# A change to a kernel

A Trainium2 kernel in raw Bass. Each change is traced through the code before it is run; then its result is given, and at the end why.

## The inputs

From the reference program:

~~~python
D_MODEL = 1024
BATCH = 1
SEQ = 512
DEPTH = 1
HEAD_DIM = 64
D_ATTN = D_MODEL // 2
D_RWKV = D_MODEL - D_ATTN
D_MIX = D_ATTN + D_RWKV
N_ATTN_HEADS = D_ATTN // HEAD_DIM
N_RWKV_HEADS = D_RWKV // HEAD_DIM
DILATED_BRANCHES = ((128, 1), (512, 4), (2048, 16))
Q_BLOCK = 128
LORA_DECAY = 32
LORA_AAA = 32
LORA_MV = 32
LORA_GATE = 96
D_FF = 4 * D_MODEL
NORM_EPS = 1e-6
GN_EPS = 64e-5
N_SHIFT = 3 * D_RWKV + LORA_DECAY + LORA_AAA + LORA_GATE
N_COLS_FIRST = 3 * D_ATTN + N_SHIFT
N_COLS_REST = N_COLS_FIRST + LORA_MV
N_ATTN_HEADS_2 = 8
ATTN_WIDTH = N_ATTN_HEADS_2 * HEAD_DIM
POOL_WIDTH = D_MODEL - ATTN_WIDTH
POOL_WINDOWS = (2, 4, 8, 16)
N_POOL_GROUPS = len(POOL_WINDOWS)
POOL_GROUP = POOL_WIDTH // N_POOL_GROUPS
IN_WIDTH = 3 * ATTN_WIDTH + POOL_WIDTH
MOBA_BLOCK = 256
MOBA_TOPK = 3
QUERY_CHUNK = 32
D_FF_2 = 4 * D_MODEL
EPS = 1e-6
_drawn_inputs = setup_inputs
def setup_inputs(seed=0):
    out = dict(first_inputs(seed))
    for name, value in second_inputs(seed + 1).items():
        if name != "x":
            out[name + "_2"] = value
    return out
def setup_inputs(seed=0):
    import zlib
    import numpy as np
    out = dict(_drawn_inputs(seed))
    spreads = {}
    factors = {'decay_up': 4.921,
     'aaa_a0': 3.62,
     'gn_w': 3.133,
     'gn_b': 8.0,
     'norm_mix_2': 7.107,
     'pool_scale_2': 21.851,
     'norm_mlp_2': 19.055,
     'norm_final_2': 7.401}
    for name, (base, spread) in spreads.items():
        noise = np.random.default_rng([zlib.crc32(name.encode()), seed]).standard_normal(out[name].shape)
        drawn = base * np.exp(spread * noise) if base else spread * noise
        out[name] = __import__('jax').numpy.asarray(drawn.astype(out[name].dtype))
    for name, factor in factors.items():
        out[name] = (out[name] * factor).astype(out[name].dtype)
    return out
~~~

## The kernel

This version passes the check below. Parts that the changes do not touch are left out, as marked.

~~~python
from contextlib import ExitStack
import numpy as np
import concourse.bass as bass
from concourse import mybir
F32 = mybir.dt.float32
F32R = mybir.dt.float32r
I32 = mybir.dt.int32
ALU = mybir.AluOpType
ACT = mybir.ActivationFunctionType
AX = mybir.AxisListType.X
P = 128
S = 512
# ... lines 13 to 15 left out
H = 8
N = 64
HP = H // 2
# ... lines 19 to 22 left out
CH = 64
# ... lines 24 to 35 left out
    at = 0
# ... lines 37 to 44 left out
def program(nc, a, out):
    with ExitStack() as ctx:
# ... lines 47 to 54 left out
        with ExitStack() as s:
            r = held(s)
            Z1 = r("Z1", [P, 2, 2, S])
            first_KA = r("first_KA", [P, 2, HP, 2, CH])
# ... lines 59 to 62 left out
            r("w_raw_rest", [P, KT * GW - 4 * HP * CH - 10 * H])
# ... lines 64 to 91 left out
        with ExitStack() as s:
            r = held(s)
            LA, KA, KG, Vb, Rm = [], [], [], [], []
            for n in range(2):
                LA.append(r(f"LA{n}", [P, 2, HP, 2, CH]))
                KA.append(r(f"KA{n}", [P, 2, HP, 2, CH]))
            for n in range(2):
                KG.append(r(f"KG{n}", [P, H, 2 * N]))
                Vb.append(r(f"Vb{n}", [P, H, N]))
                Rm.append(r(f"Rm{n}", [P, H, CH]))
# ... lines 102 to 116 left out
        with ExitStack() as s:
            r = held(s)
            qkT = r("qkT", [P, 2 * HP, S])
            Vn = r("Vn", [P, TT, 512])
            krkv = r("krkv", [P, 4 * HP, S])
            bh = r("bh", [P, HP, S])
            dC = r("dC", [P, HP, S // CH])
            lmask = r("lmask", [P, 1 + len(LEVELS), CH])
            tri = r("tri", [P, 2, CH])
            identc = r("identc", [P, CH])
            with ExitStack() as s3:
                r3 = held(s3)
                zraw = r3("zraw", [P, 2, S + 1])
                lora_up = r3("lora_up", [P, 3, 512])
                xwa = r3("xwa", [P, S])
                xag = r3("xag", [P, S])
                starts = r3("starts", [P, S])
# ... lines 134 to 140 stand in the diff
                btb = r3("btb", [P, HP, P])
                ktn = r3("ktn", [P, H, N])
                btn = r3("btn", [P, H, N])
                ysq = r3("ysq", [P, H, N])
                var = r3("var", [P, H])
                yrs = r3("yrs", [P, H])
        with ExitStack() as s:
            r = held(s)
            r("below_masks", [P, 2 * HP * S])
            big_mask = r("big_mask", [P, 1 + len(LEVELS), P])
            big_tri = r("big_tri", [P, 2, P])
        with ExitStack() as s:
            r = held(s)
            r("below_attention", [P, 2 * HP * S + TT * 512])
            bias = r("bias", [P, H, S])
            m_hi = r("m_hi", [P, HP, S], F32R)
            m_lo = r("m_lo", [P, HP, S], F32R)
# ... lines 158 to 191 left out
        WU = tmp[:, 0:2, :].rearrange("q a (h n) -> q (a h) n", n=2 * N)
        Mt = tmp[:, 2:4, :].rearrange("q s (h n) -> q s h n", n=CH)
        Tm, Qm = (hsq[:, n, :].rearrange("q (h n) -> q h n", n=CH) for n in range(2))
        yc = rstd[:, :].rearrange("q (h n) -> q h n", n=N)
        first_LA = hn_odd[:, :].rearrange("q (e p a t) -> q e p a t", e=2, p=HP, a=2)
        LA = [first_LA, LA[1], LA[0], LA[1]]
        KA = [first_KA, KA[1], KA[0], KA[1]]
        Rm = [rstd[:, :].rearrange("q (h t) -> q h t", t=CH), Rm[1], Rm[0], Rm[1]]
        ps = ctx.enter_context(nc.psum_tensor("ps", [P, 8, S], F32))
        kap, rkv = krkv[:, 0:HP, :], krkv[:, HP:4 * HP, :]
        rk, vy = rkv[:, 0:2 * HP, :], rkv[:, 2 * HP:3 * HP, :]
        kr = krkv[:, 0:2 * HP, :].rearrange("q (a p) t -> q p a t", a=2)
        names = (
            "consts_built", "eps_built", "row_loaded", "gain_spread", "page_loaded", "page_turned", "par_ready", "lora_loaded", "wpool_loaded",
            "gain_loaded", "part_squared", "pre_ready", "sd_ready", "x_rows_ready", "hn_ready", "rows_turned", "slot_free",
            "yg_ready", "hhi_ready", "third_hi", "third_lo",
            "hlo_ready", "w_hi_ready", "w_lo_ready", "mm_done", "tile_evacuated", "shifted", "squared", "square_f32",
            "lora_act", "lora_hi", "lora_lo", "lora_mm", "lora_evacuated", "kk_sq", "kk_ss", "kk_norm",
            "cum_ready", "lx_ready", "decays_ready", "kk_ready", "prep_pool",
            "bonus_in", "bonus_sum", "prep_done", "gates_folded", "scaled", "la_done", "la_masked", "ka_done", "ka_masked",
            "v_turned", "v_ready", "kap_turned", "kap_ready", "kt_turned", "kt_ready", "bt_turned", "bt_ready",
            "gv_done", "gv_ready", "r0_ready", "t_ready", "m_ready", "q_done", "q_ready", "dt_done",
            "r_turned", "r_final", "wu_done", "wu_ready", "f_done", "f_ready", "yt_done", "yt_ready", "x_done", "s_ready",
            "y_local", "y_done", "yc_ready", "ysq_ready", "var_ready", "yrs_ready", "yn_ready", "yn_turned", "y_scaled", "y_ready",
            "bias_built", "p_scaled", "s_done", "max_ready", "p_ready", "p_turned", "pt_ready",
            "pv_done", "o1_ready", "o_sd", "o_scaled", "o_turned", "mix_f32", "window_ready", "pooled",
            "wb_hi", "wb_lo", "half_hi", "half_lo", "d_hi", "s_sum", "u_ready", "c_added", "a_ready", "t_sum", "t_pool", "t_hi", "t_lo",
            "last_added", "last_square", "last_inverse", "last_rows", "out_ready", "stored",
        )
        sm = {n: sem(n) for n in names}
        w_in = [sem("w_in_even"), sem("w_in_odd")]
        x_in = [sem(f"x_in{c}") for c in range(TT)]
        blk = ctx.enter_context(nc.Block())
        def at(value, i=None, per=0):
            return value if i is None else i * per + value
        def cols(name, i=0, n=1):
            base = PAGE[name][0]
            if isinstance(i, int):
                return par[:, base + i:base + i + n]
            return par[:, bass.ds(i + base, n)]
        def block(t, i):
            return t.rearrange("p h (b t) -> p h b t", t=P)[:, :, i, :]
        def four(x, n=4):
            return x.unsqueeze(1).broadcast_to([P, n, P])
# ... lines 236 to 279 left out
        def rows(c):
            return slice(c * P, (c + 1) * P)
        def cols_of(g):
            return slice(g * GW, (g + 1) * GW)
        def landed(g):
            twice = (G_IN2 + n for n, (kind, p) in enumerate(IN2) if kind == "qk")
            return 16 * (g // 2 + 1 + sum(t <= g and t % 2 == g % 2 for t in twice))
        def half_step(tick):
            for p, t in enumerate(PAIR_AT):
# ... lines 289 to 298 left out
        def _(sp):
            def load(g, src, i=None, per=0, n=GW):
                if not (i is None and g < 2):
                    sp.wait_ge(sm["w_lo_ready"], at(g - 1, i, per))
                sp.dma_start(w_raw[:, g % 2, :, 0:n], src.rearrange("(k p) n -> p k n", p=P))\
# ... lines 304 to 306 left out
            def load_gain(dst, src):
                sp.dma_start(dst, src.broadcast_to([P, D])).then_inc(sm["gain_loaded"], 16)
# ... lines 309 to 315 left out
            for name, (row, n) in PAGE.items():
                if name.startswith("mu"):
                    start = {"mu": 0, "mu_wa": 1536, "mu_ag": 1568}[name]
                    src = a["mu_shift"][0, start:start + n * P].rearrange("(k p) -> k p", p=P)
                elif name == "r_k":
                    src = a[name].rearrange("o h n -> (o h n)").rearrange("(k p) -> k p", p=P)
                else:
                    src = a[name][0].rearrange("(k p) -> k p", p=P)
                sp.dma_start(page[row:row + n, :], src).then_inc(sm["page_loaded"], 16)
# ... lines 325 to 327 left out
            for m, src, row in ((0, "decay_up", 0), (1, "aaa_up", 32), (2, "gate_up", 32)):
                lines = a[src].shape[1]
                sp.wait_ge(sm["consts_built"], 2)
                sp.dma_start(lora_up[row:row + lines, m, :], a[src][0]).then_inc(sm["lora_loaded"], 16)
# ... lines 332 to 355 left out
            sp.wait_ge(sm["wu_done"], NB)
# ... lines 357 to 373 left out
            for n, (kind, p) in enumerate(IN2):
# ... lines 375 to 377 left out
                else:
                    sp.wait_ge(sm["w_lo_ready"], g - 1)
                    for k in range(2):
                        columns = slice(k * 512 + p * P, k * 512 + (p + 1) * P)
                        sp.dma_start(w_raw[:, g % 2, :, k * P:(k + 1) * P], w2[:, columns].rearrange("(k q) n -> q k n", q=P))\
                            .then_inc(w_in[g % 2], 16)
            for n in range(4):
                g, half, columns = G_OUT2 + n, (n + 1) % 2, slice(n // 2 * 512, n // 2 * 512 + 512)
# ... lines 386 to 400 left out
        def _(pe):
# ... lines 402 to 431 left out
            def product_natural(g, tile, then):
                for c in range(2):
                    pe.wait_ge(sm["w_lo_ready"], g + c + 1)
                    for b in range(2):
                        t = tile + 2 * c + b
                        pe.wait_ge(sm["tile_evacuated"], t - 3)
                        for q in range(2):
                            o = ps[:, t % 4, q * GW:(q + 1) * GW]
                            tok = slice((2 * b + q) * P, (2 * b + q + 1) * P)
# ... lines 441 to 447 left out
            def row_product(o, tok, g, hb, hi, lo, first, last, own=True, ks=range(KT)):
                for k in ks:
                    whi, wlo = w_hi[:, g % 2, k, :], w_lo[:, g % 2, k, :]
                    mm(o, hi[:, hb + k, tok], whi, start=first and own and k == ks[0], stop=False, skip_group_check=True)
                    mm(o, hi[:, hb + k, tok], wlo, start=False, stop=False, skip_group_check=True)
                    m = mm(o, lo[:, hb + k, tok], whi, start=False, stop=last and k == ks[-1], skip_group_check=True)
# ... lines 454 to 487 left out
            def half_tokens(n, o, w, half):
                for k in range(KT):
                    if k % 4 == 0:
                        pe.wait_ge(sm["hlo_ready"], H_NORM[n] + 4 * half + 3 + k // 4)
                    tok = slice(2 * half * P, 2 * (half + 1) * P)
# ... lines 493 to 515 left out
            def seven_products(b, q, u):
                g, tile, n = group(b, q, u), tile_at(b, q, u), seventh(b, q, u)
                low, high = slice(0, 2 * P), slice(2 * P, 4 * P)
                rhs = ((h_hi[:, 0:KH, low], h_lo[:, 0:KH, low]), (h_hi[:, KH:KT, low], h_lo[:, KH:KT, low]),
                       (th[:, 1, :, :], tl[:, 1, :, :]), (th[:, 0, :, :], tl[:, 0, :, :]), (th[:, 2, :, :], tl[:, 2, :, :]),
                       (h_hi[:, KH:KT, high], h_lo[:, KH:KT, high]), (th[:, 3, :, :], tl[:, 3, :, :]))
                def one(x, r, begin):
                    hi, lo = rhs[x]
                    o = region(b, q, u, r)
                    for k in range(KH):
                        whi, wlo = blocks(block_hi, u, x)[:, k, :], blocks(block_lo, u, x)[:, k, :]
                        mm(o, whi, hi[:, k, :], start=begin and k == 0, stop=False, skip_group_check=True)
                        mm(o, whi, lo[:, k, :], start=False, stop=False, skip_group_check=True)
                        m = mm(o, wlo, hi[:, k, :], start=False, stop=k == KH - 1, skip_group_check=True)
# ... lines 530 to 611 left out
            def lora(p):
# ... lines 613 to 616 left out
                c = slice(p * P, (p + 1) * P)
                lows = (slice(0, 32), slice(32, 64), slice(0, P))
                for some in ((0, 1), (2,)):
                    for n, (w, x) in enumerate(((up_hi, xl_hi), (up_hi, xl_lo), (up_lo, xl_hi))):
# ... lines 621 to 625 left out
                mm(ps[:, 7, :], ones64[:, :], hsq[:, 0, :], start=True, stop=True).then_inc(sm["kk_ss"], 1)
            def bonus_sum(p):
                pe.wait_ge(sm["bonus_in"], p + 1)
                mm(ps[:, 6, :], ones64[:, :], tmp[:, 1, :], start=True, stop=True).then_inc(sm["bonus_sum"], 1)
            def after_tile(g, j):
                n = 2 * (g - G_RKV) + j
                if 2 <= n <= HP + 1:
                    lora(n - 2)
                if g in PREP_IN:
                    (norm_sum, bonus_sum)[j](PREP_IN.index(g))
            for n in range(10):
                g, tile = G_RKV + n, T_RKV + 2 * n
                product(g, tile, [(tile + j) % 4 for j in range(2)], 0, h_hi, h_lo, between=lambda: after_tile(g, 0))
                after_tile(g, 1)
            def after(name, count):
                if count > 0:
                    pe.wait_ge(sm[name], count)
# ... lines 643 to 650 stand in the diff
                for p in range(HP):
                    for e, c in ((0, 0), (1, 1), (0, 1), (1, 0)):
                        m = mm(ps[half[c], bank(i) + e, p * P:(p + 1) * P], src[half[e], p, tok(i, c)], kr[half[e], p, :, tok(i, c)],
                               start=True, stop=True)
                        if p == HP - 1 and c != e:
                            m.then_inc(sm[done], 1)
            def turn_values(i):
                for p in range(HP):
                    m = mm(ps[:, bank(i), p * P:(p + 1) * P].rearrange("q (e n) -> q e n", e=2), vy[:, p, i * P:(i + 1) * P],
                           centre[:, :].rearrange("q (e n) -> q e n", e=2), start=True, stop=True)
                m.then_inc(sm["v_turned"], 1)
                for p in range(HP):
                    m = nc.tensor.transpose(ps[:, bank(i) + 1, p * P:(p + 1) * P], kap[:, p, i * P:(i + 1) * P], ident[:, :])
                m.then_inc(sm["kap_turned"], 1)
            def turn_keys(i):
                pe.wait_ge(sm["scaled"], 2 * i + 2)
                for p in range(HP):
                    m = nc.tensor.transpose(ps[:, 2, p * P:(p + 1) * P], ktb[:, p, :], ident[:, :])
                m.then_inc(sm["kt_turned"], 1)
                for p in range(HP):
                    m = nc.tensor.transpose(ps[:, 3, p * P:(p + 1) * P], btb[:, p, :], ident[:, :])
                m.then_inc(sm["bt_turned"], 1)
            def key_values(i):
                pe.wait_ge(sm["ka_masked"], 2 * i + 2)
                pe.wait_ge(sm["v_ready"], i + 1)
                pe.wait_ge(sm["kap_ready"], i + 1)
                after("kt_ready", i)
                after("bt_ready", i)
                for pair in (same_first[0:2], same_first[2:4]):
                    for p in range(HP):
                        for c, e in pair:
                            m = mm(ps[half[c], 2 + e, p * N:(p + 1) * N], KA[i][half[c], e, p, 0, :],
                                   Vb[i % 2][half[c], e * HP + p, :], start=True, stop=True)
                m.then_inc(sm["gv_done"], 1)
            nl = len(LEVELS)
# ... lines 686 to 692 stand in the diff
                pe.wait_ge(sm["t_ready"], n + 1)
                for pair in tiles(l):
                    for p in range(HP):
                        for c, e in pair:
                            h = e * HP + p
                            m = mm(ps[half[other(l, c, e)], e, p * CH:(p + 1) * CH], Mt[half[c], n % 2, h, :], Tm[half[c], h, :],
                                   start=True, stop=True)
                m.then_inc(sm["q_done"], 1)
            def update(i, l):
                n = nl * i + l
                pe.wait_ge(sm["q_ready"], n + 1)
                if l == 0:
                    pe.wait_ge(sm["r0_ready"], i + 1)
                else:
                    pe.wait_ge(sm["r_turned"], (nl - 1) * i + l)
                for pair in tiles(l):
                    for p in range(HP):
                        for c, e in pair:
                            h, x = e * HP + p, half[other(l, c, e)]
                            q, rm = Qm[x, h, :], Rm[i][x, h, :]
                            o = ps[half[c], e, 256 + p * CH:256 + (p + 1) * CH]
                            if l < nl - 1:
                                m = mm(o, rm, q, start=True, stop=True)
                            else:
                                m = mm(o, q, rm, start=True, stop=True)
                m.then_inc(sm["dt_done"], 1)
# ... lines 719 to 740 stand in the diff
                               start=True, stop=True)
                m.then_inc(sm["yt_done"], 1)
            def grow(i, b):
                if b == 2:
                    pe.wait_ge(sm["yt_ready"], i + 1)
                for p in range(HP):
                    for c, e in ((0, 0), (1, 1), (0, 1), (1, 0)):
                        h = e * HP + p
                        mm(ps[half[e], b + c, p * N:(p + 1) * N], ktn[half[c], h, :], Vb[i % 2][half[c], h, :],
                           start=p == 0, stop=False, skip_group_check=True)
                for p in range(HP):
                    for c, e in ((0, 0), (1, 1), (0, 1), (1, 0)):
                        h = e * HP + p
                        mm(ps[half[e], b + c, p * N:(p + 1) * N], btn[half[c], h, :], WU[half[c], h, N:2 * N],
                           start=False, stop=False, skip_group_check=True)
# ... lines 756 to 776 stand in the diff
                if i + 1 < NB:
                    local_outputs(i, b)
# ... lines 779 to 785 stand in the diff
                pe.wait_ge(sm["yn_ready"], i + 1)
                for p in range(HP):
                    m = nc.tensor.transpose(ps[:, b, p * P:(p + 1) * P], yc[:, 2 * p:2 * p + 2, :].rearrange("q e n -> q (e n)"),
                                            ident[:, :])
                m.then_inc(sm["yn_turned"], 1)
            def scores(n):
                p, t = n // TT, n % TT
                after("max_ready", 2 * n)
                for e in range(2):
                    mm(ps[:, 4 + e, 0:(t + 1) * P], qkT[half[e], p, t * P:(t + 1) * P], qkT[half[e], HP + p, 0:(t + 1) * P],
                       start=True, stop=True).then_inc(sm["s_done"], 1)
            def turn_weights(m):
                n, e = m // 2, m % 2
                pe.wait_ge(sm["p_ready"], m + 1)
                after("pt_ready", m)
                for j in range(n % TT + 1):
                    k = nc.tensor.transpose(ps[:, 6, j * P:(j + 1) * P], Z1[:, n % 2, e, j * P:(j + 1) * P], ident[:, :])
                k.then_inc(sm["p_turned"], 1)
# ... lines 804 to 844 left out
            def beside(i, n):
# ... lines 846 to 864 left out
                if n == 7 and i + 1 < NB:
                    after("yc_ready", i)
# ... lines 867 to 888 left out
            for i in range(NB):
# ... lines 890 to 902 left out
                else:
                    pe.wait_ge(sm["yc_ready"], i)
# ... lines 905 to 1047 left out
        def _(act):
            af = nc.scalar.activation
            def split(g, i=None, per=0, n=GW):
# ... lines 1051 to 1053 left out
                af(w_hi[:, g % 2, :, 0:n], w_raw[:, g % 2, :, 0:n], ACT.Copy).then_inc(sm["w_hi_ready"], 1)
            def evacuate(g, j, tile, dst, i=None, per=0, func=ACT.Copy, scale=1.0, bank=None):
                act.wait_ge(sm["mm_done"], at(done(g) + j + 1, i, 2 * per))
                af(dst, ps[:, tile % 4 if bank is None else bank, :], func, scale=scale).then_inc(sm["tile_evacuated"], 1)
            def part(src, c, g):
                act.drain()
                af(hn[c % 2][:, 0:src.shape[-1]], src, ACT.Square, accum_out=ssq[:, c, g:g + 1]).then_inc(sm["part_squared"], 1)
# ... lines 1061 to 1071 left out
            def upper(n, c):
                for b in range(2):
                    act.wait_ge(sm["rows_turned"], 8 * n + 2 * c + b + 1)
                    af(h_hi[:, 4 * b:4 * b + 4, rows(c)], by_k(ps[:, 4 + 2 * (c % 2) + b, :]), ACT.Copy).then_inc(sm["hhi_ready"], 1)
            roots = [0]
            def split_half(g, j, first="half_hi"):
                columns = slice(j * P, (j + 1) * P)
                af(w_hi[:, g % 2, :, columns], w_raw[:, g % 2, :, columns], ACT.Copy)\
# ... lines 1080 to 1108 left out
            def block_upper(b, q, u, n, src, count=1):
                act.wait_ge(sm["mm_done"], block_free(b, q, u, n + count - 1))
                return af(blocks(block_hi, u, n, count), src, ACT.Copy)
# ... lines 1112 to 1115 left out
            def upper_sum(b, q, u, n):
                act.wait_ge(sm["s_sum"], 4 * seventh(b, q, u) + {SUM1: 1, SUM2: 2, SUM3: 3, SUM4: 4}[n])
                src = {SUM1: S1, SUM2: S2, SUM3: raw(group(b, q, u), 2), SUM4: S4}[n]
                block_upper(b, q, u, n, src).then_inc(sm["w_hi_ready" if n == SUM3 else "wb_hi"], 1)
# ... lines 1120 to 1123 left out
            def copied(b, q, u, step):
# ... lines 1125 to 1127 left out
                af(half_slot(b, q, u, j, n), region(b, q, u, 0), ACT.Copy).then_inc(sm["u_ready"], 1)
# ... lines 1129 to 1144 left out
            def upper_t(b, n):
                src, count = ((tf1[:, 1], 3), (tf1[:, 0], 2), (tf2[:, 0], 1), (tf2[:, 1], 2))[n]
# ... lines 1147 to 1150 left out
                af(th[:, (1, 0, 2, 3)[n]], src, ACT.Copy).then_inc(sm["t_hi"], 1)
            def down_upper(g, half):
                act.wait_ge(w_in[g % 2], landed(g))
                act.wait_ge(sm["mm_done"], done(g - 1) + 2 * half + 2)
                k = slice(KH * half, KH * (half + 1))
                m = af(w_hi[:, g % 2, k, :], w_raw[:, g % 2, k, :], ACT.Copy)
# ... lines 1157 to 1194 left out
            def ffn(b):
# ... lines 1196 to 1214 left out
                for q in range(4):
# ... lines 1216 to 1225 left out
                    for c in range(4 if q < 3 else 2):
# ... lines 1227 to 1232 left out
                        for j in range(2):
# ... lines 1234 to 1237 left out
                            elif q == 0 and b == 0:
                                act.wait_ge(sm["mm_done"], done(g + c) + j + 1)
                                af(yw[:, 2 * j:2 * j + 2, cols_of(c)], two(ps[:, (tile + 2 * c + j) % 4, :]), ACT.Copy)\
# ... lines 1241 to 1263 left out
            af(par[:, 0:PAGE_ROWS], ps[:, 3, 0:PAGE_ROWS], ACT.Copy).then_inc(sm["par_ready"], 1)
            for j in range(2):
                act.wait_ge(sm["mm_done"], j + 1)
                act.wait_ge(sm["consts_built"], 2)
                af(zraw[:, j, 1:S + 1], ps[:, j, :], ACT.Copy).then_inc(sm["tile_evacuated"], 1)
            act.wait_ge(sm["lora_loaded"], 48)
            af(up_hi[:, :, :], lora_up[:, :, :], ACT.Copy).then_inc(sm["lora_hi"], 1)
# ... lines 1271 to 1275 left out
            af(xl_hi[:, 0, :], xwa[:, :], ACT.Copy).then_inc(sm["lora_hi"], 1)
            af(xl_hi[:, 1, :], xag[:, :], ACT.Copy).then_inc(sm["lora_hi"], 1)
            def lora(p):
# ... lines 1279 to 1281 left out
                af(gT[:, p, :], ps[:, 6, :], ACT.Copy).then_inc(sm["lora_evacuated"], 1)
            def norm_square(p):
# ... lines 1284 to 1286 left out
                af(tmp[:, 0, :], rk[:, HP + p, :], ACT.Copy, scale=cols("k_k", p))
# ... lines 1288 to 1323 left out
            act.wait_ge(sm["prep_pool"], HP + 1)
            def pair(b, w):
                return ps[:, b:b + 2, 0:w]
            def turned_values(i):
                act.wait_ge(sm["v_turned"], i + 1)
                af(Vb[i % 2][:, :, :].rearrange("q (e p) n -> q p e n", e=2),
                   ps[:, 2 if i else 6, :].rearrange("q (p e n) -> q p e n", e=2, n=N), ACT.Copy).then_inc(sm["v_ready"], 1)
                act.wait_ge(sm["kap_turned"], i + 1)
                af(KG[i % 2][:, :, 0:N].rearrange("q (e p) n -> q p e n", e=2),
                   ps[:, 3 if i else 7, :].rearrange("q (p e n) -> q p e n", e=2, n=N), ACT.Copy).then_inc(sm["kap_ready"], 1)
            def turned_keys(i):
                act.wait_ge(sm["kt_turned"], i + 1)
                af(ktn[:, :, :].rearrange("q (e p) n -> q p e n", e=2),
                   ps[:, 2, :].rearrange("q (p e n) -> q p e n", e=2, n=N), ACT.Copy).then_inc(sm["kt_ready"], 1)
                act.wait_ge(sm["bt_turned"], i + 1)
                af(btn[:, :, :].rearrange("q (e p) n -> q p e n", e=2),
                   ps[:, 3, :].rearrange("q (p e n) -> q p e n", e=2, n=N), ACT.Copy).then_inc(sm["bt_ready"], 1)
            def key_values(i):
# ... lines 1342 to 1364 stand in the diff
                af(ysq[:, :, :], yc[:, :, :], ACT.Square, scale=N ** -0.5).then_inc(sm["ysq_ready"], 1)
            def weights(m):
                n, e = m // 2, m % 2
                w = (n % TT + 1) * P
                at_ = m // 8 * 8 + e * TT + n % TT
                act.wait_ge(sm["max_ready"], m + 1)
                af(Z1[:, n % 2, e, 0:w], Z1[:, n % 2, e, 0:w], ACT.Exp, bias=negmax1[:, m:m + 1], scale=-1.0,
                   accum_out=rowsum1[:, at_:at_ + 1]).then_inc(sm["p_ready"], 1)
            def turned_weights(m):
                w = (m // 2 % TT + 1) * P
                act.wait_ge(sm["p_turned"], m + 1)
                if m > 1:
                    act.wait_ge(sm["pv_done"], m - 1)
                af(PT1[:, m % 2, 0:w], ps[:, 6, 0:w], ACT.Copy).then_inc(sm["pt_ready"], 1)
            def mix_squares(t):
                act.wait_ge(sm["o1_ready"], HP)
                act.wait_ge(sm["pv_done"], 4 * H)
                for c in range(t, t + 2):
# ... lines 1383 to 1386 left out
            def upper_mix(c):
                af(h_hi[:, c, :], qkT[:, c, :], ACT.Copy).then_inc(sm["hhi_ready"], 1)
            def turned_mix(c):
                act.wait_ge(sm["o_turned"], c + 1)
                af(qkT[:, c, :], ps[:, 4 + c % 2, :], ACT.Copy, scale=cols("attn_out_gain", c)).then_inc(sm["mix_f32"], 1)
# ... lines 1392 to 1419 left out
            def natural_v(g, tile):
                for c in range(2):
                    split(g + c + 1)
                    for b in range(2):
# ... lines 1424 to 1427 left out
                        af(Vn[:, 2 * b:2 * b + 2, c * GW:(c + 1) * GW],
                           ps[:, (tile + 2 * c + b) % 4, :].rearrange("p (t n) -> p t n", t=2), ACT.Copy)\
# ... lines 1430 to 1432 left out
            for i in range(NB):
                for l in range(nl):
# ... lines 1435 to 1438 left out
                    dst, ready = (Tm, "t_ready") if l < nl - 1 else (Rm[i], "r_final")
                    af(dst[:, :, :].rearrange("q (e p) t -> q e (p t)", e=2), ps[:, 0:2, 256:512], ACT.Copy).then_inc(sm[ready], 1)
# ... lines 1441 to 1445 left out
            def upper_output(p, columns, blocks):
                act.wait_ge(sm["y_ready"], blocks)
                af(y_hi[:, p, columns], vy[:, p, columns], ACT.Copy).then_inc(sm["hhi_ready"], 1)
# ... lines 1449 to 1451 left out
            upper_output(slice(0, HP), slice(0, 2 * P), 2)
            upper_output(slice(0, HP), rows(2), 3)
# ... lines 1454 to 1464 left out
            def turned_weights2(m):
# ... lines 1466 to 1468 left out
                af(PT2[:, m % 2, 0:w], ps[:, 6, 0:w], ACT.Copy).then_inc(sm["pt_ready"], 1)
            def tick(n):
# ... lines 1471 to 1476 left out
                if n in (12, 20):
                    p = (n - 12) // 8
                    act.wait_ge(sm["pv_done"], 4 * H + TT * (p + 1))
                    af(qkT[:, p, :], ps[:, 7, :], ACT.Copy).then_inc(sm["mix_f32"], 1)
                if n in (33, 34):
                    act.wait_ge(sm["mm_done"], done(G_OUT2))
                    af(h_hi[:, n - 33, :], qkT[:, n - 33, :], ACT.Copy).then_inc(sm["hhi_ready"], 1)
                if n in (36, 44):
                    p = 2 + (n - 36) // 8
                    act.wait_ge(sm["pv_done"], 4 * H + TT * (p + 1))
                    af(h_hi[:, p, :], ps[:, 7, :], ACT.Copy).then_inc(sm["hhi_ready"], 1)
            def mixed(n, j):
# ... lines 1489 to 1492 left out
                else:
                    act.wait_ge(sm["mm_done"], done(g) + j + 1)
                    af(Vn[:, 2 * j:2 * j + 2, p * GW:(p + 1) * GW], two(ps[:, (tile + j) % 4, :]), ACT.Copy)\
                        .then_inc(sm["tile_evacuated"], 1)
            def in_and_attention():
# ... lines 1498 to 1502 left out
                def upper_pooled(g):
                    act.wait_ge(sm["pooled"], g + 1)
                    af(m_hi[:, g, :], ps[:, 6 + g % 2, :], ACT.Copy, scale=cols("pool_scale_2", g)).then_inc(sm["hhi_ready"], 1)
# ... lines 1506 to 1524 left out
            for p in range(2):
                upper_output(slice(2 * p, 2 * p + 2), rows(3), NB)
# ... lines 1527 to 1572 left out
            af(xn[:, TT - 1, 0:S], xn[:, TT - 1, 0:S], ACT.Copy, scale=sd[:, TT - 1:TT]).then_inc(sm["last_rows"], 1)
        @blk.vector
        def _(dve):
# ... lines 1576 to 1580 left out
            def lower(h, k, src):
                dve.wait_ge(sm["hhi_ready"], h + k + 1)
                v.tensor_tensor(h_lo[:, k, :], src, h_hi[:, k, :].bitcast(F32), ALU.subtract).then_inc(sm["hlo_ready"], 1)
# ... lines 1584 to 1587 left out
            def scaled_rows(c, at_, dst, gain=gpre):
                return v.scalar_tensor_tensor(out=dst, in0=xn[:, c, :], scalar=sd[:, at_:at_ + 1], in1=gain,
# ... lines 1590 to 1605 left out
            def lower_rest(g):
                dve.wait_ge(sm["w_hi_ready"], g + 1)
                dve.wait_ge(sm["w_lo_ready"], g)
                columns = slice(P, 2 * P)
# ... lines 1610 to 1657 left out
            def block_lower(u, n, src, count=1):
                return v.tensor_tensor(blocks(block_lo, u, n, count), src, blocks(block_hi, u, n, count).bitcast(F32), ALU.subtract)
            def lower_block(b, q, u, n):
                g = group(b, q, u)
                src = {A11: w_raw[:, g % 2, :, 0:P], SUM1: S1, SUM2: S2, SUM3: raw(g, 2), SUM4: S4, A22: raw(g, 3)}[n]
                if n == SUM3:
                    dve.wait_ge(sm["w_hi_ready"], g + 1)
                    block_lower(u, n, src).then_inc(sm["w_lo_ready"], 1)
                else:
                    dve.wait_ge(sm["wb_hi"], block_at(b, q, u, n))
                    block_lower(u, n, src, 2 if n == A11 else 1).then_inc(sm["wb_lo"], 1)
            def down_lower(b, q, half):
# ... lines 1670 to 1674 left out
                k = slice(KH * half, KH * (half + 1))
# ... lines 1676 to 1693 left out
            def sums_t():
                def banks(k):
                    return [(slice(c * P, (c + 1) * P), by_k(ps[:, 4 + 2 * c + k, :])) for c in range(2)]
# ... lines 1697 to 1708 left out
            def lower_t(b, n):
                src, at_ = ((tf1[:, 1], 1), (tf1[:, 0], 0), (tf2[:, 0], 2), (tf2[:, 1], 3))[n]
                dve.wait_ge(sm["t_hi"], 4 * b + n + 1)
                v.tensor_tensor(tl[:, at_], src, th[:, at_].bitcast(F32), ALU.subtract).then_inc(sm["t_lo"], 1)
# ... lines 1713 to 1743 left out
            def add_rows(dst, tile, g, j, columns):
                dve.wait_ge(sm["mm_done"], done(g) + j + 1)
                o = dst[:, 2 * j:2 * j + 2, columns]
# ... lines 1747 to 1827 left out
            def shift(slot, dst, mu):
                v.tensor_tensor(hn_odd[:, slot * S:(slot + 1) * S], zraw[:, slot, 0:S], zraw[:, slot, 1:S + 1], ALU.subtract)
                dve.drain()
                v.scalar_tensor_tensor(out=dst, in0=hn_odd[:, slot * S:(slot + 1) * S], scalar=mu, in1=zraw[:, slot, 1:S + 1],
# ... lines 1832 to 1845 left out
            def prep_decayed(p):
                dve.wait_ge(sm["decays_ready"], p + 1)
                v.tensor_tensor(rk[:, HP + p, :], rk[:, HP + p, :], eI, ALU.mult)
                v.tensor_copy(dC[:, p, :], eD[:, CH - 1:S:CH])
# ... lines 1850 to 1866 left out
            for j, (dst, mu) in enumerate(((xwa, "mu_wa"), (xag, "mu_ag"))):
                dve.wait_ge(sm["tile_evacuated"], j + 1)
                shift(j, dst[:, :], cols(mu))
            dve.nop().then_inc(sm["prep_done"], 1)
            def lower_lora(n, dst, src, hi):
                dve.wait_ge(sm["lora_hi"], n)
                v.tensor_tensor(dst, src, hi.bitcast(F32), ALU.subtract).then_inc(sm["lora_lo"], 1)
# ... lines 1874 to 1899 left out
            def masked(i, dst, done, ready):
                for e in range(2):
                    dve.wait_ge(sm[done], 2 * i + 2)
                    v.tensor_tensor(dst[i][:, e, :, :, :].rearrange("q p a t -> q p (a t)"),
# ... lines 1904 to 1906 left out
            def first_inverse(i):
                dve.wait_ge(sm["r0_ready"], i + 1)
                v.transpose(Tm[:, :, :].rearrange("q h t -> q (h t)"), Rm[i][:, :, :].rearrange("q h t -> q (h t)"))\
                    .then_inc(sm["t_ready"], 1)
            def received(i, b):
                dve.wait_ge(sm["yt_done"], i + 1)
                v.tensor_tensor(Yt[:, :, :, :].rearrange("q p c t -> q c p t"), ps[:, b:b + 2, 0:256].rearrange("q c (p t) -> q c p t", t=CH),
                                rk[:, 0:HP, i * P:(i + 1) * P].rearrange("q p (c t) -> q c p t", c=2), ALU.add)\
                    .then_inc(sm["yt_ready"], 1)
            def decay(i, c):
                n = 2 * i + c
                v.tensor_tensor(Sd[:, :, :], Sc[:, n % 3, :, :], dC[:, :, n:n + 1].broadcast_to([P, HP, N]), ALU.mult)
                dve.drain()
            def advanced(i, c, b):
                n = 2 * i + c
                dve.wait_ge(sm["x_done"], n + 1)
                v.tensor_tensor(Sc[:, (n + 1) % 3, :, :], Sd[:, :, :], ps[:, b + c, 0:256].rearrange("q (p n) -> q p n", n=N), ALU.add)\
                    .then_inc(sm["s_ready"], 1)
# ... lines 1925 to 1930 left out
            def normalised(i):
# ... lines 1932 to 1935 left out
                v.tensor_tensor(yc[:, :, :], yc[:, :, :], yrs[:, :].unsqueeze(2).broadcast_to([P, H, N]), ALU.mult)\
# ... lines 1937 to 1974 left out
            def beside(i, n):
# ... lines 1976 to 1987 left out
                if n == 7 and i + 1 < NB:
                    masked(i + 1, LA, "la_done", "la_masked")
                if n == 8 and i:
                    variance(i - 1)
                if n == 8 and i + 1 < NB:
                    masked(i + 1, KA, "ka_done", "ka_masked")
                if n == 9 and i + 1 < NB:
                    first_inverse(i + 1)
            v.memset(Sc[:, 0, :, :], 0.0).then_inc(sm["s_ready"], 1)
            masked(0, LA, "la_done", "la_masked")
# ... lines 1998 to 2000 left out
            masked(0, KA, "ka_done", "ka_masked")
            biased(0)
            biased(1)
            for i in range(NB):
                for l in range(nl):
                    n = nl * i + l
                    dve.wait_ge(sm["q_done"], n + 1)
                    v.tensor_tensor(Qm[:, :, :].rearrange("q (e p) t -> q e p t", e=2),
                                    identc[:, :].unsqueeze(1).unsqueeze(1).broadcast_to([P, 2, HP, CH]),
                                    ps[:, 0:2, 0:256].rearrange("q e (p t) -> q e p t", t=CH), ALU.subtract).then_inc(sm["q_ready"], 1)
# ... lines 2011 to 2014 left out
                    if l < nl - 1:
                        dve.wait_ge(sm["t_ready"], n + 2)
                        low, high, whole = slice(0, CH), slice(CH, P), slice(0, P)
                        for dst, src, e in ((whole, whole, 0), (low, high, 1), (high, low, 1)):
                            m = v.transpose(Rm[i][dst, e * HP:(e + 1) * HP, :].rearrange("q p t -> q (p t)"),
                                            Tm[src, e * HP:(e + 1) * HP, :].rearrange("q p t -> q (p t)"))
                        m.then_inc(sm["r_turned"], 1)
# ... lines 2022 to 2029 left out
            lower_output(1, slice(0, HP), slice(0, 2 * P))
            lower_output(2, slice(0, HP), rows(2))
# ... lines 2032 to 2044 left out
            for p in range(2):
                lower_output(3 + p, slice(2 * p, 2 * p + 2), rows(3))
# ... lines 2047 to 2066 left out
            def lower_mix(p, src):
                dve.wait_ge(sm["hhi_ready"], H_OUT2 + HP + p + 1)
                v.tensor_tensor(h_lo[:, p, :], src, h_hi[:, p, :].bitcast(F32), ALU.subtract).then_inc(sm["hlo_ready"], 1)
# ... lines 2070 to 2080 left out
            def window(g):
# ... lines 2082 to 2084 left out
                for s in range(g + 1):
                    src, dst = upad[:, s % 2, :], upad[:, (s + 1) % 2, :]
                    v.tensor_tensor(dst[:, 16:16 + S], src[:, 16:16 + S], src[:, 16 - 2 ** s:16 - 2 ** s + S], ALU.add)
# ... lines 2088 to 2114 left out
            def last_down1(c):
# ... lines 2116 to 2121 left out
                columns = slice(2 * GW, 4 * GW)
# ... lines 2123 to 2169 left out
            for c in range(2):
                dve.wait_ge(sm["mm_done"], done(g) + c + 1)
                last_sum(c, slice(2 * GW, 4 * GW)).then_inc(sm["tile_evacuated"], 1)
# ... lines 2173 to 2175 left out
            last_sum(c, slice(2 * GW, 3 * GW)).then_inc(sm["last_added"], 1)
            dve.wait_ge(sm["mm_done"], done(g) + 2 + 1)
            last_sum(2, slice(2 * GW, 4 * GW)).then_inc(sm["tile_evacuated"], 1)
# ... lines 2179 to 2184 left out
            last_sum(c, slice(3 * GW, 4 * GW), 4).then_inc(sm["tile_evacuated"], 1)
# ... lines 2186 to 2192 left out
        def _(pool):
# ... lines 2194 to 2227 left out
            g_.memset(starts[:, 0:S:CH], 0.0).then_inc(sm["consts_built"], 1)
# ... lines 2229 to 2233 left out
            for m in range(2):
                block_diagonal(big_tri[:, m, :], CH)
# ... lines 2236 to 2244 left out
            pool.drain()
            for c in range(2):
                q = slice(c * CH, (c + 1) * CH)
                g_.tensor_copy(lmask[q, :, :], big_mask[q, :, q])
                g_.tensor_copy(tri[q, :, :], big_tri[q, :, q])
                g_.tensor_copy(identc[q, :], ident[q, q])
            pool.drain()
            pool.nop().then_inc(sm["prep_pool"], 1)
            for p in range(HP):
                pool.wait_ge(sm["cum_ready"], p + 1)
                g_.tensor_tensor(lx, tmp[:, 3, :], kap[:, p, :], ALU.subtract).then_inc(sm["lx_ready"], 1)
                pool.wait_ge(sm["decays_ready"], p + 1)
                pool.wait_ge(sm["bonus_in"], p + 1)
                g_.tensor_tensor(rk[:, p, :], rk[:, p, :], eD, ALU.mult)
                g_.tensor_tensor(bh[:, p, :], bh[:, p, :], eI, ALU.mult)
                pool.drain()
                pool.wait_ge(sm["kk_ready"], p + 1)
# ... lines 2262 to 2268 stand in the diff
                    pool.wait_ge(sm["bt_turned"], i)
                for dst, src in ((ktb, rk[:, HP:2 * HP, :]), (btb, bh)):
                    g_.tensor_tensor(dst[:, :, :].rearrange("q p (c t) -> q p c t", t=CH),
                                     src[:, :, i * P:(i + 1) * P].rearrange("q p (c t) -> q p c t", t=CH),
                                     dC[:, :, 2 * i:2 * i + 2].unsqueeze(3).broadcast_to([P, HP, 2, CH]), ALU.mult)\
                        .then_inc(sm["scaled"], 1)
            def lower_part(i):
                return LA[i][:, :, :, 0, :].rearrange("q e p t -> q (e p) t")
            def spread(x):
                return x.unsqueeze(1).broadcast_to([P, H, CH])
            def first_inverse(i):
                pool.wait_ge(sm["la_masked"], 2 * i + 2)
                if i > 1:
                    pool.wait_ge(sm["wu_done"], i - 1)
                g_.tensor_tensor(Rm[i][:, :, :], lower_part(i), spread(lmask[:, 0, :]), ALU.mult)
                pool.drain()
                g_.tensor_tensor(Rm[i][:, :, :], spread(identc[:, :]), Rm[i][:, :, :], ALU.subtract).then_inc(sm["r0_ready"], 1)
# ... lines 2286 to 2375 left out
            def other_half(n, g):
                pool.wait_ge(sm["w_hi_ready"], g + 1)
                pool.wait_ge(sm["half_lo"], 2 * n - 1)
                columns = slice(P, 2 * P)
# ... lines 2380 to 2417 left out
        array = np.ascontiguousarray(inputs[name])
# ... lines 2419 to 2423 left out
~~~

## The check

Each version is built for the chip and then run in the instruction-level simulator with its race detector on. The run must end, and the outputs must be finite and agree with the reference within bounds. A version can fail by a data race, a semaphore race, a deadlock, NaN or inf, wrong values, a read of memory that it has not written, or a refusal by the build. The simulator fills memory that was never written with NaN and refuses most reads of bytes that still belong to an earlier tile.

## Change 1, to the kernel above

~~~diff
--- before.py
+++ after.py
@@ -134,7 +134,7 @@
             with ExitStack() as s3:
                 r3 = held(s3)
                 Yt = r3("Yt", [P, HP, 2, CH])
-                Fb = r3("Fb", [P, 2, HP, P])
+                Fb = r3("Fb", [P, 2, HP, N])
                 Sc = r3("Sc", [P, 3, HP, N])
                 Sd = r3("Sd", [P, HP, N])
                 ktb = r3("ktb", [P, HP, P])
@@ -643,8 +643,8 @@
             def tok(i, c):
                 return slice(i * P + c * CH, i * P + (c + 1) * CH)
             half = (slice(0, CH), slice(CH, P))
+            all_tiles = ((0, 0), (1, 0), (0, 1), (1, 1))
             same_first = ((0, 0), (1, 1), (1, 0), (0, 1))
-            crossed_first = ((1, 0), (0, 1), (0, 0), (1, 1))
             def bank(i):
                 return 2 if i else 6
             def gram(i, src, done):
@@ -686,7 +686,7 @@
             def other(l, c, e):
                 return c ^ e if l else c
             def tiles(l):
-                return (((0, 0), (1, 0), (0, 1), (1, 1)),) if l else (same_first[0:2], same_first[2:4])
+                return (all_tiles,) if l else (same_first[0:2], same_first[2:4])
             def double(i, l):
                 n = nl * i + l
                 pe.wait_ge(sm["m_ready"], n + 1)
@@ -719,22 +719,21 @@
             def solve(i, b):
                 pe.wait_ge(sm["r_final"], i + 1)
                 pe.wait_ge(sm["gv_ready"], i + 1)
-                for pair in (same_first[0:2], same_first[2:4]):
-                    for p in range(HP):
-                        for c, e in pair:
-                            h = e * HP + p
-                            m = mm(ps[half[c], b + e, p * P:(p + 1) * P], Rm[i][half[c], h, :], KG[i % 2][half[c], h, :],
-                                   start=True, stop=True)
+                for p in range(HP):
+                    for c, e in all_tiles:
+                        h = e * HP + p
+                        m = mm(ps[half[c ^ e], b + e, p * P:(p + 1) * P], Rm[i][half[c], h, :], KG[i % 2][half[c], h, :],
+                               start=True, stop=True)
                 m.then_inc(sm["wu_done"], 1)
             def carry(i, b):
-                pe.wait_ge(sm["wu_ready"], 2 * i + 2)
+                pe.wait_ge(sm["wu_ready"], 3 * i + 3)
                 for p in range(HP):
                     for c, e in ((0, 0), (1, 1), (0, 1), (1, 0)):
                         h = e * HP + p
                         m = mm(ps[half[e], b + c, p * N:(p + 1) * N], WU[half[c], h, 0:N], btn[half[c], h, :], start=True, stop=True)
                 m.then_inc(sm["f_done"], 1)
             def receive(i, b):
-                pe.wait_ge(sm["f_ready"], 2 * i + 2)
+                pe.wait_ge(sm["f_ready"], i + 1)
                 for p in range(HP):
                     for c, e in ((0, 0), (1, 1), (0, 1), (1, 0)):
                         m = mm(ps[half[e], b + c, p * CH:(p + 1) * CH], WU[half[c], e * HP + p, 0:N], LA[i][half[c], e, p, 1, :],
@@ -756,21 +755,20 @@
             def advance(i, c, b):
                 pe.wait_ge(sm["s_ready"], 2 * i + c + 1)
                 for p in range(HP):
-                    m = mm(ps[:, b + c, p * N:(p + 1) * N], Fb[:, c, p, :], Sc[:, (2 * i + c) % 3, p, :],
-                           start=False, stop=p == HP - 1, skip_group_check=True)
+                    for e in range(2):
+                        m = mm(ps[half[e], b + c, p * N:(p + 1) * N], Fb[half[e], c, p, :], Sc[half[e], (2 * i + c) % 3, p, :],
+                               start=False, stop=p == HP - 1, skip_group_check=True)
                 m.then_inc(sm["x_done"], 1)
             def local_outputs(i, b):
                 pe.wait_ge(sm["yt_ready"], i + 1)
-                for n, pair in enumerate((crossed_first[0:2], crossed_first[2:4])):
-                    for p in range(HP):
-                        for c, e in pair:
-                            mm(ps[half[c], b + e, p * N:(p + 1) * N], KA[i][half[c], e, p, 1, :], Vb[i % 2][half[c], e * HP + p, :],
-                               start=p == 0, stop=False, skip_group_check=True)
-                for pair in (crossed_first[0:2], crossed_first[2:4]):
-                    for p in range(HP):
-                        for c, e in pair:
-                            m = mm(ps[half[c], b + e, p * N:(p + 1) * N], LA[i][half[c], e, p, 1, :], WU[half[c], e * HP + p, N:2 * N],
-                                   start=False, stop=False, skip_group_check=True)
+                for p in range(HP):
+                    for c, e in all_tiles:
+                        mm(ps[half[c ^ e], b + e, p * N:(p + 1) * N], KA[i][half[c], e, p, 1, :], Vb[i % 2][half[c], e * HP + p, :],
+                           start=p == 0, stop=False, skip_group_check=True)
+                for p in range(HP):
+                    for c, e in all_tiles:
+                        m = mm(ps[half[c ^ e], b + e, p * N:(p + 1) * N], LA[i][half[c], e, p, 1, :], WU[half[c], e * HP + p, N:2 * N],
+                               start=False, stop=False, skip_group_check=True)
                 m.then_inc(sm["y_local"], 1)
             def outputs(i, b):
                 pe.wait_ge(sm["s_ready"], 2 * i + 3)
@@ -779,7 +777,7 @@
                 pe.wait_ge(sm["y_local"], i + 1)
                 for p in range(HP):
                     for e, c in ((0, 0), (1, 1), (0, 1), (1, 0)):
-                        m = mm(ps[half[c], b + e, p * N:(p + 1) * N], Yt[half[e], p, c, :], Sc[half[e], (2 * i + c) % 3, p, :],
+                        m = mm(ps[half[c ^ e], b + e, p * N:(p + 1) * N], Yt[half[e], p, c, :], Sc[half[e], (2 * i + c) % 3, p, :],
                                start=False, stop=p == HP - 1, skip_group_check=True)
                 m.then_inc(sm["y_done"], 1)
             def turn_output(i, b):
@@ -1342,23 +1340,23 @@
                 act.wait_ge(sm["gv_done"], i + 1)
                 af(KG[i % 2][:, :, N:2 * N].rearrange("q (e p) n -> q e p n", e=2),
                    pair(2, 256).rearrange("q e (p n) -> q e p n", n=N), ACT.Copy).then_inc(sm["gv_ready"], 1)
+            low, high = slice(0, CH), slice(CH, P)
+            placed = ((slice(0, P), slice(0, P), 0), (low, high, 1), (high, low, 1))
             def solved(i, b):
                 act.wait_ge(sm["wu_done"], i + 1)
-                for e in range(2):
-                    af(WU[:, e * HP:(e + 1) * HP, :], ps[:, b + e, :].rearrange("q (p n) -> q p n", n=2 * N), ACT.Copy,
+                for dst, src, e in placed:
+                    af(WU[dst, e * HP:(e + 1) * HP, :], ps[src, b + e, :].rearrange("q (p n) -> q p n", n=2 * N), ACT.Copy,
                        scale=-1.0).then_inc(sm["wu_ready"], 1)
             def carried(i, b):
                 act.wait_ge(sm["f_done"], i + 1)
-                for e in range(2):
-                    q = slice(64 * e, 64 * e + 64)
-                    af(Fb[q, :, :, q], ps[q, b:b + 2, 0:256].rearrange("q c (p n) -> q c p n", n=N), ACT.Copy)\
-                        .then_inc(sm["f_ready"], 1)
+                af(Fb[:, :, :, :], ps[:, b:b + 2, 0:256].rearrange("q c (p n) -> q c p n", n=N), ACT.Copy).then_inc(sm["f_ready"], 1)
             def output(i, b):
                 act.wait_ge(sm["y_done"], i + 1)
                 if i:
                     act.wait_ge(sm["yn_turned"], i)
-                af(yc[:, :, :].rearrange("q (p e) n -> q e p n", e=2), pair(b, 256).rearrange("q e (p n) -> q e p n", n=N),
-                   ACT.Copy).then_inc(sm["yc_ready"], 1)
+                for dst, src, e in placed:
+                    m = af(yc[dst, e::2, :], ps[src, b + e, 0:256].rearrange("q (p n) -> q p n", n=N), ACT.Copy)
+                m.then_inc(sm["yc_ready"], 1)
                 act.drain()
                 if i:
                     act.wait_ge(sm["y_ready"], i)
@@ -2262,7 +2260,6 @@
                 g_.tensor_tensor(bh[:, p, :], bh[:, p, :], tmp[:, 2, :], ALU.mult).then_inc(sm["prep_pool"], 1)
             pool.wait_ge(sm["prep_done"], HP + 1)
             pool.wait_ge(sm["prep_pool"], HP + 1)
-            g_.memset(Fb[:, :, :, :], 0.0)
             nl = len(LEVELS)
             def scale_block(i):
                 if i:
~~~

### Trace

1. Hunks in order.
- `Fb` shrinks from `[P,2,HP,P]` to `[P,2,HP,N]`, so later tiles of `s3` move down 512 floats.
- `crossed_first` goes and `all_tiles` arrives; `tiles(l)` keeps its values.
- `solve` writes `half[c ^ e]` of bank `b+e`.
- `carry` waits `wu_ready` 3i+3; `receive` waits `f_ready` i+1.
- `advance` becomes two 64-row products per p.
- `local_outputs` and `outputs` write `half[c ^ e]`.
- ACT `solved`, `carried` and `output` follow; `solved` and `output` use `placed`.
- Pool's memset of `Fb` goes.

2. Is the half swap undone everywhere? `solve` puts (c,e)=(0,1) in the high half of bank b+1 and (1,1) in the low half. `placed` has `(low, high, 1)` and `(high, low, 1)`: WU low takes PSUM high, so token half 0 returns to partitions 0-63. For e=0 the whole range is copied straight. `output` does the same, and `yc[dst, e::2, :]` picks heads 2p+e, matching the old `"(p e) n"`. Values agree.

3. Counts. `solved` increments `wu_ready` three times per block: 3, 6, ..., and `3 * i + 3` is the full count for i=0, 1 and 3. `carried` increments `f_ready` once; `receive` waits i+1. `output` increments `yc_ready` once, on the third copy. Does that cover the first two? The Trainium skill's PSUM page calls ScalarE's queue strict FIFO, and the DVE `r_turned` triple has the same form. `act.drain()` follows before ACT's own `Square`.

4. Operands. ACT reads 64 partitions from 64 and writes from 0, both PSUM to SBUF at quadrant starts, with one partition range per operand. The free shape `[HP, 2N]` = 4 x 128 fits the bank slice of 512 floats. `yc[dst, e::2, :]` is 4 x 64, against 256 columns read. Legal shapes.

5. `Fb` without the memset: is anything unwritten read? `carried` writes all of `Fb[:, :, :, :]` from both halves, and `carry` has filled all four (c,e) regions for every p. `advance` reads `Fb[half[e], c, p, :]`, K=64 and M=64, against `Sc[half[e], ...]`. The old off-diagonal zeros contributed nothing, so the product is the same. Nothing unwritten is read.

6. Moved bytes, in floats: Fb 512-1024, Sc 1024-1792, Sd 1792-2048, ktb 2048-2560, btb 2560-3072, ktn 3072-3584, btn 3584-4096, ysq 4096-4608. Below lie zraw 0-1026, lora_up 1032-2568, xwa to 3080, xag to 3592, starts to 4104. `Sc[:, 0]` now touches zraw's last two floats, which DVE's own `shift` reads long before. Pool's ktb/btb writes wait `prep_done` HP+1, and ACT's ktn/btn follow from `scaled` through PE. The DVE reads of lora_up, xwa and xag stand in preparation code partly left out, ahead of the main loop. No new unordered overlap appears in the printed lines.

7. `solve` tiles: row c, column c^e, bank b+e. For one bank and column half there is exactly one c, hence one row tile. `double` for l>0 already writes `ps[half[other(l, c, e)], e, ...]` from `half[c]`, the same geometry. No two row tiles meet in one bank x quadrant here.

8. `local_outputs`: row c into column c^e of bank b+e, for both the KA and LA passes. `start=p==0` clears each bank x quadrant once, since each (c,e) owns its region. `outputs` then adds from row e: for c=1, e=0 that is row 0 onto a region row 1 filled. Row tiles change, and `pe.wait_ge(sm["y_local"], i + 1)` stands between; `y_local` rides on the last LA product, so that pair is ordered.

9. `advance` against `grow`. `grow` writes `ps[half[e], b + c, ...]` with operands at `half[c]`: row c, column e. Its last trip, p=3, ends (c,e)=(0,1): row 0, column 1, bank b; then (1,0): row 1, column 0, bank b+1. The new `advance(i, 0, b)` writes `ps[half[e], b + 0, ...]` from `Fb[half[e]]`: for e=1, row 1, column 1, bank b. So row tile 1 adds to the bytes row tile 0 has just been adding to. Formerly K was 128 and the product took every row group, so no second row tile existed.

10. Does a wait separate them? `grow` carries no increment at all. `advance` waits `s_ready` >= 2i+c+1. At i=0, c=0 that is 1, supplied by `v.memset(Sc[:, 0, :, :], 0.0).then_inc(sm["s_ready"], 1)` before the loop. At i=1 it is 3, supplied by `advanced(0, 1)`, which follows block 0's `x_done`, not block 1's `grow`. At i=3 it is 7, likewise from block 2. For c=1 it is 2i+2, which needs `x_done` of `advance(i, 0)`, after `grow`; that one is ordered.

11. Does queue order suffice? The Trainium skill's PSUM page says two TensorE writes from different row tiles of one tiling mode into one bank x quadrant raise a collision, and that software must synchronise them. Its TensorE page says packed tiles start about 4 ns apart. Two products separate grow's (0,1), p=3 from advance's e=1, p=0, on other tiles, so the two may overlap. In-order completion does not stop simultaneous writes.

12. Could a call in between order it? The callers are left out. If `receive` came after `grow`, a later `yt_ready` wait would cover it; but for b==2 `grow` itself waits `yt_ready` first, so `receive` precedes it there. Another unseen wait cannot be excluded.

13. Weighing: layout, counts, first writes and half swaps hold. The one open place is `advance(i, 0, b)`, e=1, against `grow`'s (0,1) products: same bank, same quadrant, different row tiles, with no printed wait between. The sibling change of row tile in `outputs` does have a wait. The forecast is a PSUM conflict reported as a race, with doubt left by the unseen calls.

Verdict before the run: it fails with a data race (chance of passing: 36 in 100).

### Result

The version failed with a data race.

~~~text
PsumBankConflict: PSUM bank conflict (core 0): PE WRITE(ps) and the earlier PE WRITE(ps) both use PSUM bank 2, partitions 64-95, and nothing orders them: the earlier instruction is PE instruction #1383 and engine PE is only synchronized with PE instructions through #1330. PSUM collision: two Tensor Engine matmuls from different row tiles (stationary operands at SBUF partitions 0 and 64, tiling mode 64x64) write the same PSUM bank quadrant (partitions 64-127 and 64-127) without ordering. The PE array runs different row tiles of one tiling mode concurrently; on trn2 this is NRT error 1004 (PSUM_COLLISION) at 4 or more fp32 columns per matmul and silently wrong sums at 1-2 columns.
Prior Instruction I-1883 :  PE Matmult out=[dt.float32@ps_set+263360:[[4096, 64], [1, 64]]] in=[dt.float32@tmp_set+960:[[2048, 64], [1, 64]], dt.float32@btn_set+448:[[512, 64], [1, 64]]] start_tensor_calc=False stop_tensor_calc=False tile_size=(64, 64) tile_position=(0, 64) 
Current Instruction I-1887 :  PE Matmult out=[dt.float32@ps_set+263168:[[4096, 64], [1, 64]]] in=[dt.float32@Sc_set+49152:[[768, 64], [1, 64]], dt.float32@Fb_set+32768:[[512, 64], [1, 64]]] start_tensor_calc=False stop_tensor_calc=False tile_size=(64, 64) tile_position=(64, 64) 
~~~

## Trying a fix

Steps 9 and 10 found this. I-1883 is `grow`'s (0,1), p=3 product (`btn`+448 is h=7) on row tile 0; I-1887 is `advance`'s e=1, p=0 product (`Fb`+32768 is partition 64). Waits reach only #1330, so `advance` needs `grow`'s completion, #1383 included.

~~~diff
--- before.py
+++ after.py
@@ -213,5 +213,5 @@
             "gv_done", "gv_ready", "r0_ready", "t_ready", "m_ready", "q_done", "q_ready", "dt_done",
             "r_turned", "r_final", "wu_done", "wu_ready", "f_done", "f_ready", "yt_done", "yt_ready", "x_done", "s_ready",
-            "y_local", "y_done", "yc_ready", "ysq_ready", "var_ready", "yrs_ready", "yn_ready", "yn_turned", "y_scaled", "y_ready",
+            "grown", "y_local", "y_done", "yc_ready", "ysq_ready", "var_ready", "yrs_ready", "yn_ready", "yn_turned", "y_scaled", "y_ready",
             "bias_built", "p_scaled", "s_done", "max_ready", "p_ready", "p_turned", "pt_ready",
             "pv_done", "o1_ready", "o_sd", "o_scaled", "o_turned", "mix_f32", "window_ready", "pooled",
@@ -751,7 +751,9 @@
                     for c, e in ((0, 0), (1, 1), (0, 1), (1, 0)):
                         h = e * HP + p
-                        mm(ps[half[e], b + c, p * N:(p + 1) * N], btn[half[c], h, :], WU[half[c], h, N:2 * N],
-                           start=False, stop=False, skip_group_check=True)
+                        m = mm(ps[half[e], b + c, p * N:(p + 1) * N], btn[half[c], h, :], WU[half[c], h, N:2 * N],
+                               start=False, stop=False, skip_group_check=True)
+                m.then_inc(sm["grown"], 1)
             def advance(i, c, b):
+                pe.wait_ge(sm["grown"], i + 1)
                 pe.wait_ge(sm["s_ready"], 2 * i + c + 1)
                 for p in range(HP):
~~~

The increment rides on the last `btn` product, and matmuls complete in order, so the wait for i+1 covers all of `grow(i)` before either half of `advance`. One count per block is likely, as `advance` adds to what `grow` left. The new semaphore is used on PE alone. What remains is a second row-tile conflict or moved-byte race that the first stop hid, likeliest around `local_outputs` and its left-out callers. Chance of passing: 77 in 100.

The patched version passed the check.

The patched version passed in the simulator; it was not run on a chip. `advance` now waits until `grow(i)` has completed, which cures the fault and keeps every line of the change. It gives up any overlap of `grow`'s last products with `advance`, including those in different banks. That `grow` runs once per block was inferred with its callers left out; the run bears the count out. Only the products of `advance` with c=0 and e=1 lacked the order: for c=0 and e=0 the row tile is the same as in `grow`, and for c=1 the wait on `s_ready` already covers `grow`.

## Why change 1 failed

The Trainium skill's PSUM page gives the deciding rule, and the message repeats it: TensorE writes from different row tiles of one tiling mode may not meet unordered in one bank and quadrant. Before the change `Fb[:, c, p, :]` used all 128 rows, zeros included, so `advance` was no second 64-row tile. A chip could raise the collision error if the two overlap: that page measured error 1004 at four or more fp32 columns, and these products write 64.

The trace in hindsight. The trace's forecast was right. Steps 9 to 11 decided it, and they hold.

Step 12 rested on left-out callers. The failing run settles that doubt: no unseen wait ordered the two products. The patched version keeps the half swaps, the removed memset and the new counts, so under the simulator those closings stand. Step 6's closing on the moved bytes still rested partly on left-out preparation code; the passing run reported no race there.

To carry over. When a change alters the row tile of a TensorE product, compare it with the row tile of every other TensorE write to the same PSUM bank and quadrant, whether or not the products accumulate. For each pair of one tiling mode whose row tiles differ, find a completion wait, direct or through other engines, or an explicit drain of TensorE, that orders the two.
